# A change to a kernel

A Trainium2 kernel in raw Bass. Each change is traced through the code before it is run; then its result is given, and at the end why.

## The inputs

From the reference program:

~~~python
D_MODEL = 1024
BATCH = 1
SEQ = 256
DEPTH = 1
DEC_BATCH = 8
DEC_SEQ = 4
PAST_LEN = 1024
PAGE_SIZE = 128
M_HEADS = 4
M_DH = D_MODEL // 8
M_WIDTH = M_HEADS * M_DH
M_CHUNK = 64
A_HEADS = 8
A_KV = 2
A_HPG = A_HEADS // A_KV
A_DH = 64
A_WIDTH = A_HEADS * A_DH
CMP_STRIDE = 16
CMP_LEN = 2 * CMP_STRIDE
SEL_LEN = 64
N_SEL = 16
WINDOW = 512
Q_BLOCK = 128
SEL_Q_BLOCK = 64
ROPE_THETA = 500000.0
ROT_DIM = A_DH // 4
ATT_SCALE = A_DH ** -0.5
N_EXPERTS = 32
TOP_K = 4
D_EXPERT = D_MODEL
SWIGLU_LIMIT = 7.0
SWIGLU_ALPHA = 1.702
MOE_BLOCK = 128
EPS = 1e-6
IN_SIZES = (M_WIDTH, M_WIDTH, M_WIDTH, M_WIDTH, M_HEADS, M_HEADS, A_WIDTH, 6 * A_KV * A_DH, 3 * A_HEADS, D_MODEL, D_MODEL)
N_IN = 4 * M_WIDTH + 2 * M_HEADS + A_WIDTH + 6 * A_KV * A_DH + 3 * A_HEADS + 2 * D_MODEL
F_GATE_OFF = 4 * M_WIDTH + M_HEADS
kernel_name = 'hybrid_mlstm_nsa_moe_adaln_step'
~~~

The reference program's inputs, by name, type and shape:

~~~text
x_prompt: float32 [1, 256, 1024]
x_sample: float32 [8, 4, 1024]
cache_nsa_kv: float32 [1, 80, 128, 4, 2, 64]
state_win_kv: float32 [1, 8, 512, 2, 2, 64]
state_mlstm_C: float32 [1, 8, 4, 128, 128]
state_mlstm_n: float32 [1, 8, 4, 128]
state_mlstm_m: float32 [1, 8, 4]
page_table: int32 [8, 8]
c_prompt: float32 [1, 1024]
c_sample: float32 [8, 1024]
w_ada: float32 [1, 1024, 6144]
b_ada: float32 [1, 6144]
g_mix: float32 [1, 1024]
g_ffn: float32 [1, 1024]
w_in: float32 [1, 1024, 5408]
b_in: float32 [1, 5408]
q_norm_g: float32 [1, 64]
k_norm_g: float32 [1, 3, 64]
cmp_pe_k: float32 [1, 32, 64]
cmp_pe_v: float32 [1, 32, 64]
cmp_w_k: float32 [1, 32, 64, 64]
cmp_w_v: float32 [1, 32, 64, 64]
w_up_m: float32 [1, 512, 1024]
w_up_a: float32 [1, 512, 1024]
w_out: float32 [1, 1024, 1024]
w_router: float32 [1, 1024, 32]
b_router: float32 [1, 32]
w_gu: float32 [1, 32, 1024, 2048]
b_gu: float32 [1, 32, 2048]
w_dn: float32 [1, 32, 1024, 1024]
b_dn: float32 [1, 32, 1024]
~~~

## The kernel

This version passes the check below. Parts that the changes do not touch are left out, as marked.

~~~python
import numpy as np
import concourse.bass as bass
from concourse import mybir
from contextlib import ExitStack
F32 = mybir.dt.float32
BF16 = mybir.dt.bfloat16
I32 = mybir.dt.int32
U32 = mybir.dt.uint32
ALU = mybir.AluOpType
ACT = mybir.ActivationFunctionType
AX = mybir.AxisListType
P = 128
# ... lines 13 to 16 left out
TILES = [(0, 128), (128, 128), (256, 32)]
PAST = 1024
PAGE = 128
MH, MD = 4, 128
AH, KV, HPG, DH = 8, 2, 4, 64
# ... lines 22 to 32 left out
ZV, ZI, ZF, ZQ, ZKV, ZG, ZN = 0, 512, 516, 520, 1032, 1800, 1824
ROW_CHUNKS = [(1024, 512, 0), (2048, 512, 512), (2560, 512, 1024), (3072, 288, 1536)]
# ... lines 35 to 40 left out
def constants():
    t = {}
    i = np.arange(P)
    t["ident"] = np.eye(P)
# ... lines 45 to 103 left out
    cols, at = {}, 0
# ... lines 105 to 108 left out
class Steps:
    def __init__(self, eng, own, sem):
        self.eng, self.own, self.sem, self.count = eng, own, sem, {}
    def __call__(self, ins, name=None):
        name = name or self.own
        self.count[name] = self.count.get(name, 0) + 1
        ins.then_inc(self.sem(name), 1)
        self.eng.wait_ge(self.sem(name), self.count[name])
def program(nc, a, outs):
    _, CC = constants()
    ncols = max(e for _, e in CC.values())
# ... lines 120 to 122 left out
    with ctx:
# ... lines 124 to 126 left out
        def sem(name):
            if name not in names:
                names[name] = ctx.enter_context(nc.semaphore(name))
            return names[name]
# ... lines 131 to 136 left out
        def K(name, rows=P, lo=0, hi=None):
            b, e = CC[name]
            return C[0:rows, b + lo:(b + hi if hi is not None else e)]
        at = [NW * WORDS]
        def take(*shape, dt=F32):
            n = int(np.prod(shape))
            words = n if dt != BF16 else (n + 1) // 2
            words += words % 2
            assert at[0] + words <= ARENA, (at[0] + words, ARENA)
            v = arena[:, at[0]:at[0] + words]
            at[0] += words
            if dt != F32:
                v = v.bitcast(dt)
            v = v[:, 0:n]
            if len(shape) == 2:
                v = v.rearrange("p (a b) -> p a b", a=shape[0])
            if len(shape) == 3:
                v = v.rearrange("p (a b c) -> p a b c", a=shape[0], b=shape[1])
            return v
# ... lines 156 to 196 left out
        def left_early(eng, who):
            barriers[who] = barriers.get(who, 0) + 1
            eng.nop().then_inc(sem("stage_left"), 1)
# ... lines 200 to 207 left out
        def chunk_of(tag):
            kind, n = tag[0:2]
            if kind == "ada":
                rows = slice(tag[2] * 512, tag[2] * 512 + 512)
                return kt_(A["w_ada"][0][rows, n * D:(n + 1) * D])
            c, w = (ROW_CHUNKS[n][0], ROW_CHUNKS[n][1]) if kind == "row" else (COL_CHUNKS[n], 512)
            return kt_(w_in[:, c:c + w])
        for tag in [("ada", 0), ("ada", 1)] + STAGE1 + [("col", n) for n in GATE_CHUNKS]:
            for full in ([tag + (0,), tag + (1,)] if tag[0] == "ada" else [tag]):
                chunks.append((full, chunk_of(full)))
        chunks.append((("up_m", 0), kt_(A["w_up_m"][0])))
        chunks.append((("up_a", 0), kt_(A["w_up_a"][0])))
        for n in range(2):
            chunks.append((("out", n), kt_(A["w_out"][0][:, n * 512:(n + 1) * 512])))
        NCHUNK = len(chunks)
        chunk_at = {c[0]: n for n, c in enumerate(chunks)}
        FIRST_UP = chunk_at[("up_m", 0)]
        SPARE = NW + 2
        slots.append(arena[:, mq.offset:mq.offset + WORDS])
        slot_of = [0, 1, 2, 0, SPARE, 1, 2, 0, SPARE, 1, 0, SPARE, 2, 0, 1, 2, 1, 2] + [0, 1, 2, 0, 2] + [0, 1, NW, NW + 1]
        assert len(slot_of) == FIRST_UP + 4
        def before_in_slot(n):
            return [k for k in range(n) if slot_of[k] == slot_of[n]]
        def weights(pe, tag):
            n = chunk_at[tag]
            pe.wait_ge(sem(f"weights_{slot_of[n]}"), 16 * (len(before_in_slot(n)) + 1))
            src = chunks[n][1]
            t, w = src.shape[1], src.shape[2]
            return slots[slot_of[n]][:, 0:t * w].rearrange("p (t n) -> p t n", t=t)
        flat = x.rearrange("p a b -> p (a b)")
        at[0] = AFTER_MQ
        C0h = take(2, 1024)
        n0r = take(P)
        n0s = take(MH, P)
        m0T = take(8)
        GATES = at[0]
        gi, gf, gb, ga_, gM, gnd, gml = (take(NTOK) for _ in range(7))
        gtmp = take(NTOK)
        gws, gwi = take(32), take(32)
        gwc = take(8)
        mfin = take(16)
        moT = take(MH, NTOK)
        HEADS = at[0]
        Cpr = take(2, P)
        npr = take(MH, P)
        aT = take(3, 4)
        ndT = take(3, 4)
        wsT, wiT, wcT = take(4), take(4), take(4)
        wcb = take(32)
        n0T = take(32)
        nqT = take(4)
        WT = take(2, 416)
        STt = take(2, 416)
        vw = take(2, 256)
        wsb = take(2, 8)
        vwb = take(2, 1024)
        numI = take(2, 256)
        hrw = take(2, 384)
        den = take(2, 4)
        HEADS_END = at[0]
        CTh = flat[:, 0:2048].rearrange("p (a b) -> p a b", a=2)
        at[0] = HEADS
        sq = take(512)
        qn = take(2, 512)
        qr = take(2, 512)
        ptc = arena[:, qn.offset:qn.offset + 2 * P].rearrange("p (a b) -> p a b", a=2)
        vc_own = arena[:, qn.offset + 512:qn.offset + 1024]
        rt = take(4, 64)
        rs8 = take(8)
        qg = take(DH)
        kg = take(3, DH)
        pair = take(1024)
        cTp = take(2, 3, P)
        y2c = take(2, 128)
        kcT = take(16)
        vcT = take(16)
        tmpT = take(16)
        vc_heads = take(AH, 16)
        sc_c = take(2, 128)
        idx_f = take(64)
        idx_t = take(64)
        pgf = take(64)
        HEADS_END = max(HEADS_END, at[0])
        at[0] = oT.offset
        rowbias = take(ZN)
        csil = take(8, 32)
        mix_cols = take(3, 8)
        smod = take(2, 8, 9)
        ssum = take(3)
        rstd = take(3)
        assert at[0] <= w2.offset
        krow = arena[:, oT.offset:oT.offset + 768].rearrange("p (a b) -> p a b", a=2)
        at[0] = GATES
        crow = take(D)
        ctmp = take(D)
        rows85 = take(P)
        quarters_of = take(2, 256)
        assert at[0] <= HEADS
        sqs = arena[:, mq.offset:mq.offset + D]
        gffn = pair
        assert mq.offset + WORDS <= n0r.offset
        at[0] = ARENA - 16 * NTOK
        gT = take(16, NTOK)
        mod = arena[:, gT.offset:gT.offset + 4 * D]
        KEPT = ARENA - 16 * NTOK - 348
        assert HEADS_END <= KEPT, (HEADS_END, KEPT)
        at[0] = KEPT
        gt24 = take(3, 24)
        stat = take(4, 16)
        grd = take(4, 3)
        idx_u = take(32, dt=U32)
        pgi = take(64, dt=I32)
        assert at[0] <= ARENA - 16 * NTOK, at[0]
        Su, PTu, ob = (x[:, n, :].rearrange("p (a b) -> p a b", a=2) for n in range(3))
        at[0] = 0
        pt_even = take(8, 1024)
        Ss = take(1056)
        Sw = take(544)
        PTs = take(9, P)
        kc2 = take(2, 64)
        vc2 = take(2, 64)
        t2 = take(P)
        y22 = take(2 * P)
        vcr2 = take(2, P)
        PTc = take(P)
        imp = take(64)
        pnrm = take(64)
        Sc = take(64)
        assert at[0] <= 3 * WORDS
        at[0] = hT.offset
        wn_even = take(2, 4, 256)
        at[0] = BASE
        pts, wns = (pt_even, take(8, 1024)), (wn_even, take(2, 4, 256))
        cT = take(2, 1024)
        ksT = take(2, 1024)
        kwT = cT[:, 0, :].rearrange("p (b n) -> p b n", b=2)
        cTk = (cT, zr[:, 0:2, 0:1024])
        cTs = [c.rearrange("p g (u s) -> p g u s", u=8) for c in cTk]
        PTw = zr[:, 2, 0:640].rearrange("p (t n) -> p t n", t=5)
        imb = take(4, 16)
        st4 = take(16)
        warm = take(2)
        qTr = take(2, 32)
        qrTr = take(2, 32)
        orow = zr[:, 2, 640:896].rearrange("p (r d) -> p r d", r=4)
        blk_max = zr[:, 2, 896:930]
        assert at[0] <= KEPT, at[0]
        def ze(i, n, c, w):
            return zr[0:n, i, c:c + w]
        def kvrows(i, n, kind, g=None):
            c = ZKV + kind * 128
            return ze(i, n, c, 128) if g is None else ze(i, n, c + g * DH, DH)
        ident = K("ident")
        UNITS = [(br, i, g, jp) for br in range(2) for i in range(2) for g in range(2) for jp in range(2)]
        chunk_last = {}
        GATE_GROUPS = [(c, m) for c in GATE_CHUNKS for m in range(4)]
        def quarters(w):
            return [(c0, min(P, w - c0)) for c0 in range(0, w, P)]
        def cols_of(lo, n):
            return b_in[lo:lo + n * P].rearrange("(a p) -> a p", p=P)
        def bc(v, n):
            return v.partition_broadcast(n)
        NEAR = CC["eps"][1]
        first = [(crow[0:1, :], A["c_prompt"]), (crow[1:9, :], A["c_sample"]), (C[:, 0:NEAR], A["tables"][:, 0:NEAR])]
        rows_in = [(x[:, 0, :], A["x_prompt"][0][0:128]), (x[:, 1, :], A["x_prompt"][0][128:256]),
                   (x[0:32, 2, :], A["x_sample"].rearrange("b t d -> (b t) d"))]
# ... lines 374 to 384 left out
        for kind, name in enumerate(("cmp_w_k", "cmp_w_v")):
            src = A[name][0].rearrange("(h u r) d e -> r h d u e", h=2, r=2)
            for par in range(2):
                for half in range(2):
                    further.append((w2[par * DH:(par + 1) * DH, kind, :, half * DH:(half + 1) * DH], src[par, half]))
        L1_FIRST, L1_SMALL = len(first), len(small)
        def view_at(v_, *shape):
            o = v_.offset
# ... lines 393 to 396 left out
        at[0] = BASE
# ... lines 398 to 408 left out
        at[0] = w2.offset
        gate1 = take(2, D)
        assert at[0] <= BASE
        at[0] = 5 * WORDS
# ... lines 413 to 417 left out
        at[0] = 38400
# ... lines 419 to 439 left out
        at[0] = 41000
        bias3 = take(3 * D, dt=BF16)
        assert at[0] <= gT.offset
        at[0] = gT.offset + 8 * NTOK
# ... lines 444 to 450 left out
        at[0] = NE * WORDS
# ... lines 452 to 457 left out
        at[0] = after_small
# ... lines 459 to 467 left out
        at[0] = gT.offset
        first_parts = take(3, D, dt=BF16)
        assert at[0] <= gT.offset + 8 * NTOK
        at[0] = scale2.offset + D
# ... lines 472 to 482 left out
        def pe_late(pe, mm, tr, col_chunk, used):
# ... lines 484 to 503 left out
            def turn_rows(k, half):
# ... lines 505 to 508 left out
                for j in range(4):
                    last = tr(b[:, j * n:(j + 1) * n], h2[0:n, i, (4 * half + j) * P:(4 * half + j + 1) * P])
# ... lines 511 to 522 left out
            def unread(count):
                n = len(tags["s"])
                pe.wait_ge(sem("s_drained"), n - 3)
                for _ in range(count):
                    mm(bank_s[n % 4][:, :], ident, C[:, 0:512], True, True)
            def unread_last(count):
                pe.wait_ge(sem("s_drained"), len(tags["s"]))
                for _ in range(count):
                    mm(bank_s[2][:, :], ident, C[:, 0:512], True, True)
# ... lines 532 to 583 left out
            def turn(bank, rows, per):
                for j in range(4):
                    c = j // per * per * P + j % per
                    last = tr(ebank(bank)[:, j * P:(j + 1) * P], rows[:, c:c + (P - 1) * per + 1:per])
# ... lines 588 to 599 left out
            def pe_block(e):
# ... lines 601 to 632 left out
                for c in range(2):
                    if c == 1:
                        pe.wait_ge(sem("gated_ready"), e + 1)
                        for i, (o, n) in enumerate(TILES):
                            last = tr(ebank(6)[:, o:o + n], goh[0:n, i, :])
# ... lines 638 to 720 left out
        def ve_late(ve, v, got, copy, tt, ts, stt, red, recip):
# ... lines 722 to 815 left out
            for name in ("gu_drained", "y_drained", "sum_drained"):
                ve.nop().then_inc(sem(name), 1)
# ... lines 818 to 927 left out
        def se_late(se, act, got):
# ... lines 929 to 958 left out
            se.nop().then_inc(sem("spread_turned"), 1)
# ... lines 960 to 1076 left out
        def _(pe):
            def mm(out, l, r, first, last):
                return pe.matmul(out, l, r, start=first, stop=last)
            def tr(out, in_):
                n = in_.shape[0]
                return pe.transpose(out, in_, ident[0:n, 0:n])
# ... lines 1083 to 1087 left out
            for t in range(8):
                last = tr(b[:, t * 9:t * 9 + 9], crow[0:9, t * P:(t + 1) * P])
            filled("v", last)
            for i, (o, n) in enumerate(TILES):
                pe.wait_ge(sem("x_normed"), i + 1)
                for half in range(2):
                    b = fill(pe, "s", ("hT", i, half))
                    for j in range(4):
                        last = tr(b[:, j * n:(j + 1) * n], x[0:n, i, (4 * half + j) * P:(4 * half + j + 1) * P])
# ... lines 1097 to 1113 left out
            def ada_turn(part):
                after(pe, "v", ("ada", part))
                b = fill(pe, "v", ("adaT", part))
                for a_ in range(2):
                    last = tr(b[:, a_ * P:(a_ + 1) * P], quarters_of[:, part, a_ * P:(a_ + 1) * P])
# ... lines 1119 to 1123 left out
            filled("s", tr(b[:, 0:85], rows85[0:85, :]))
# ... lines 1125 to 1159 left out
            def gate_groups(count):
                for _ in range(count):
                    col_group(*next(groups))
            def turn_tile(i):
                o, n = TILES[i]
                pe.wait_ge(sem("q_rows"), i + 1)
                for name, src in (("q", qn), ("qr", qr)):
                    b = fill(pe, "s", (name, i))
                    for j in range(4):
                        last = tr(b[:, j * n:(j + 1) * n], src[0:n, i % 2, j * P:(j + 1) * P])
# ... lines 1170 to 1172 left out
                tr(b[:, 0:n], kvrows(i, n, 2))
                filled("s", tr(b[:, n:2 * n], kvrows(i, n, 4)))
            def prompt_out(i):
                pe.wait_ge(sem("cmp_probs"), i + 1)
                b = fill(pe, "s", ("pc", i))
                filled("s", tr(b[:, 0:P], sc_c[:, i, :]))
# ... lines 1179 to 1190 left out
            for name, c in (("gi", ZI), ("gf", ZF)):
                b = fill(pe, "v", name)
                for i, (o, n) in enumerate(TILES):
                    last = tr(b[0:4, o:o + n], ze(i, n, c, 4))
# ... lines 1195 to 1204 left out
            for kp in range(4):
                c = (kp % 2) * 512 + (kp // 2) * P
                last = tr(b[:, kp * P:(kp + 1) * P], pair[:, c:c + P])
# ... lines 1208 to 1211 left out
            for kind in range(2):
                for u in range(8):
                    last = mm(b[:, kind * 48:kind * 48 + 48], w2[:, kind, u, :], cTp[:, kind, :, u:P:8], u == 0, u == 7)
# ... lines 1215 to 1221 left out
            filled("v", tr(b[:, 0:P], vc_heads.rearrange("p h n -> p (h n)")))
# ... lines 1223 to 1240 left out
            filled("v", tr(b[:, 0:32], n0r[0:32, :]))
# ... lines 1242 to 1244 left out
            for i, (o, n) in enumerate(TILES):
                tr(b[0:n, i * 4:i * 4 + 4], ga_[0:4, o:o + n])
                tr(b[0:n, 12 + i * 4:16 + i * 4], gnd[0:4, o:o + n])
            tr(b[0:32, 24:28], gws[0:4, :])
            tr(b[0:32, 28:32], gwi[0:4, :])
            filled("v", tr(b[0:8, 32:36], gwc[0:4, :]))
# ... lines 1251 to 1255 left out
            for h in range(MH):
                q_, k_ = mq[:, h, :], mq[:, 4 + h, :]
                b = fill(pe, "v", ("krow", h))
                for i, (o, n) in enumerate(TILES):
                    last = tr(b[0:n, o:o + P], k_[:, o:o + n])
# ... lines 1261 to 1269 left out
                for half in range(2):
                    b = fill(pe, "s", ("CT", h, half))
                    for j in range(4):
                        bb = half * 4 + j
                        last = tr(b[:, j * P:(j + 1) * P], C0h[:, h % 2, bb * P:(bb + 1) * P])
# ... lines 1275 to 1279 left out
                v_ = [ze(i, n, ZV + h * MD, MD) for i, (o, n) in enumerate(TILES)]
                mm(b[:, 0:128], S_[:, 0:128], v_[0], True, True)
                mm(b[:, 128:129], S_[:, 0:128], one, True, True)
                mm(b[:, 129:257], S_[:, 128:256], v_[0], True, False)
                mm(b[:, 129:257], S_[:, 256:384], v_[1], False, True)
                mm(b[:, 257:258], S_[:, 128:256], one, True, False)
                mm(b[:, 257:258], S_[:, 256:384], one, False, True)
                mm(b[0:32, 258:386], S_[0:32, 384:416], v_[2], True, True)
                filled("v", mm(b[0:32, 386:387], S_[0:32, 384:416], one[0:32, :], True, True))
                after(pe, "s", ("CT", h, 1))
                b = fill(pe, "v", ("numI", h))
                for j in range(2):
                    for c in range(4):
                        bb = 4 * j + c
                        mm(b[32 * c:32 * c + 32, j * P:(j + 1) * P], q_[:, 256:288], CTh[:, h % 2, bb * P:(bb + 1) * P], True, True)
                filled("v", mm(b[0:32, 256:264], q_[:, 256:288], n0T[:, h:32:4], True, True))
                gate_groups(HEAD_GATES[h][1])
                pe.wait_ge(sem("inter_rows"), h + 1)
                b = fill(pe, "v", ("numIT", h))
                mm(b[0:32, 0:128], K("own_batch", P, 0, 32), numI[:, h % 2, 0:128], True, False)
                filled("v", mm(b[0:32, 0:128], K("own_batch", P, 32, 64), numI[:, h % 2, 128:256], False, True))
                gate_groups(HEAD_GATES[h][2])
                pe.wait_ge(sem("state_ops"), h + 1)
                kr = krow[:, h % 2, :]
                b = fill(pe, "v", ("Cp", h))
                mm(b[:, 0:128], vw[:, h % 2, 0:128], kr[:, 0:128], True, False)
                mm(b[:, 0:128], vw[:, h % 2, 128:256], kr[:, 128:256], False, True)
                mm(b[0:1, 128:256], WT[:, h % 2, 255:256], kr[:, 0:128], True, False)
                filled("v", mm(b[0:1, 128:256], WT[:, h % 2, 383:384], kr[:, 128:256], False, True))
                for half in range(2):
                    b = fill(pe, "v", ("Cs", h, half))
                    for j in range(4):
                        bb = half * 4 + j
                        last = mm(b[:, j * P:(j + 1) * P], vwb[0:32, h % 2, bb * P:(bb + 1) * P], kr[0:32, 256:384], True, True)
                    filled("v", last)
                b = fill(pe, "v", ("ns", h))
                filled("v", mm(b[0:8, 0:128], wsb[0:32, h % 2, :], kr[0:32, 256:384], True, True))
                gate_groups(HEAD_GATES[h][3])
                pe.wait_ge(sem("head_rows"), h + 1)
                b = fill(pe, "v", ("hmT", h))
                for i, (o, n) in enumerate(TILES):
                    last = tr(b[:, o:o + n], hrw[0:n, h % 2, o:o + P])
                filled("v", last)
                gate_groups(HEAD_GATES[h][4])
            def scores(u):
                br, i, g, jp = UNITS[u]
                keys = (kselT, kwinT)[br]
                nk = (i + 1) * P
                b = fill(pe, "v", ("sc", u))
                gp = slice(g * DH, (g + 1) * DH)
                for hh in range(2):
                    last = mm(b[:, hh * nk:(hh + 1) * nk], qrT[gp, 2 * jp + hh, i * P:(i + 1) * P], keys[gp, 0:nk], True, True)
                filled("v", last)
            assert next(groups, None) is None
            def turned(u):
                br, i, g, jp = UNITS[u]
                nt = i + 1
                pe.wait_ge(sem("probs"), 2 * (u + 1))
                b = fill(pe, "s", ("pt", u))
                for m in range(2 * nt):
                    last = tr(b[:, m * P:(m + 1) * P], Su[:, u % 2, m * P:(m + 1) * P])
                filled("s", last)
            def weighted(u):
                br, i, g, jp = UNITS[u]
                nt = i + 1
                after(pe, "s", ("pt", u))
                b = fill(pe, "v", ("pv", u))
                for hh in range(2):
                    for t in range(nt):
                        m = hh * nt + t
                        last = mm(b[:, hh * DH:(hh + 1) * DH], PTu[:, u % 2, m * P:(m + 1) * P], kvrows(t, P, 3 + 2 * br, g), t == 0, t == nt - 1)
                filled("v", last)
            unit_steps = iter(range(len(UNITS) + 2))
            def unit():
                k = next(unit_steps, None)
                if k is not None:
                    if k < len(UNITS):
                        scores(k)
                    if 0 <= k - 1 < len(UNITS):
                        turned(k - 1)
                    if k >= 2:
                        weighted(k - 2)
            barrier(pe, "pe")
            def rows_of(r):
                return [pts[r % 2][:, m, :].rearrange("p (r c) -> p r c", r=2) for m in range(8)]
            def turn(r, part):
                tv = rows_of(r)
                for m2, kind in turned_groups(r, part):
                    pe.wait_ge(sem(f"cache_rows_{r % 2}_{m2}"), 32 * (r // 2 + 1))
                    ring = "vs"[kind]
# ... lines 1370 to 1379 stand in the diff
                for q4 in quads:
                    b = fill(pe, "s", ("ks", r, q4))
                    for q in range(4):
                        m, par = (4 * q4 + q) // 2, q % 2
                        last = tr(b[:, q * P:(q + 1) * P], tv[m][:, par, 2 * P:3 * P])
                    filled("s", last)
            def compress(r, kind):
                after(pe, "vs"[kind], ("cT", r, kind, 3))
                b = fill(pe, "v", ("cmp_s", r, kind))
                for u in range(8):
                    last = mm(b[:, 0:2 * P], w2[:, kind, u, :], cTk[kind][:, :, u * P:(u + 1) * P], u == 0, u == 7)
                filled("v", last)
            def window(r):
                pe.wait_ge(sem(f"win_rows_{r % 2}"), 32 * (r // 2 + 1))
                for q2 in range(2):
                    b = fill(pe, "s", ("kw", r, q2))
                    for q in range(4):
                        last = tr(b[:, q * P:(q + 1) * P], wns[r % 2][:, q2, q, 0:P])
                    filled("s", last)
            def norm(r):
                pe.wait_ge(sem("kc_squared"), 2 + r)
                b = fill(pe, "s", ("kc_mean", r))
                filled("s", mm(b[:, 0:P], K("half_mean"), t2[:, :], True, True))
            def near(r):
                window(r)
                keys(r, (0, 1, 2))
            def rows(r):
                pe.wait_ge(sem("vc_shifted"), r + 1)
                b = fill(pe, "v", ("vc_rows", r))
                for b2 in range(2):
                    last = tr(b[0:NC_S, b2 * P:(b2 + 1) * P], vc2[:, b2, 0:NC_S])
                filled("v", last)
            def four(tag, width, lhs, rhs):
                b = fill(pe, "v", tag)
                for c in range(4):
                    b2, g = c // 2, c % 2
                    gp = slice(g * DH, (g + 1) * DH)
                    last = mm(b[32 * c:32 * c + 32, 0:width], lhs(gp, b2), rhs(gp, b2), True, True)
                filled("v", last)
            up_steps = iter(range(8))
            def up(r, count):
                if r < 3:
                    return
                for _ in range(count):
                    m = next(up_steps)
                    if m == 0:
                        cur["up"] = weights(pe, ("up_m", 0))
                    b = fill(pe, "v", ("up_m", m))
                    for t in range(4):
                        last = mm(b[:, 0:NTOK], cur["up"][:, t, m * P:(m + 1) * P], hmT[:, t, :], t == 0, t == 3)
                    filled("v", last)
                    if m == 7:
                        used(("up_m", 0), "v")
            def score(r):
                pe.wait_ge(sem("kc_ready"), 2 + r)
                four(("sc_c", r), NC_S, lambda gp, b2: qTr[gp, b2, :], lambda gp, b2: kc2[gp, b2, 0:NC_S])
                four(("sc_n", r), 32, lambda gp, b2: qrTr[gp, b2, :], lambda gp, b2: kselT[gp, 256:288])
                keys(r, (3,))
                after(pe, "s", ("kw", r, 1))
                four(("sc_w", r), 512, lambda gp, b2: qrTr[gp, b2, :], lambda gp, b2: kwT[gp, b2, :])
                four(("sc_v", r), 32, lambda gp, b2: qrTr[gp, b2, :], lambda gp, b2: kwinT[gp, 256:288])
            def pick(r):
                pe.wait_ge(sem("cmp_norm"), r + 1)
                b = fill(pe, "v", ("imp", r))
                filled("v", mm(b[:, 0:NC_S], K("head_sum"), pnrm[:, 0:NC_S], True, True))
                b = fill(pe, "s", ("PTc", r))
                filled("s", tr(b[0:NC_S, 0:P], pnrm[:, 0:NC_S]))
            def spans(r):
                for half in range(2):
                    after(pe, "s", ("ks", r, 2 + half))
                    four(("sc_s", r, half), 512, lambda gp, b2: qrTr[gp, b2, :],
                         lambda gp, b2: ksT[gp, b2, half * 512:(half + 1) * 512])
            def recent(r):
                after(pe, "s", ("PTc", r))
                b = fill(pe, "v", ("o_c", r))
                for c in range(4):
                    b2, g = c // 2, c % 2
                    last = mm(b[32 * c:32 * c + 32, 0:DH], PTc[0:NC_S, 32 * c:32 * c + 32], vcr2[0:NC_S, b2, g * DH:(g + 1) * DH], True, True)
                filled("v", last)
                pe.wait_ge(sem("win_probs"), r + 1)
                b = fill(pe, "s", ("PTw", r))
                for t in range(4):
                    last = tr(b[:, t * P:(t + 1) * P], Sw[:, t * P:(t + 1) * P])
                filled("s", last)
                b = fill(pe, "s", ("PTv", r))
                filled("s", tr(b[0:32, 0:P], Sw[:, 512:544]))
# ... lines 1466 to 1477 left out
            def select(r):
                tv = rows_of(r)
                for half in range(2):
                    pe.wait_ge(sem("sel_probs"), 2 * r + half + 1)
                    b = fill(pe, "s", ("PTs", r, half))
                    for t in range(4):
                        last = tr(b[:, t * P:(t + 1) * P], Ss[:, (half * 4 + t) * P:(half * 4 + t + 1) * P])
                    filled("s", last)
                b = fill(pe, "s", ("PTn", r))
                filled("s", tr(b[0:32, 0:P], Ss[:, 1024:1056]))
                b = fill(pe, "v", ("o_s", r))
                for t in range(8):
                    if t % 4 == 0:
                        after(pe, "s", ("PTs", r, t // 4))
                    for c in range(4):
                        b2, g = c // 2, c % 2
                        v_ = tv[4 * b2 + t // 2][:, t % 2, 3 * P + g * DH:3 * P + (g + 1) * DH]
                        mm(b[32 * c:32 * c + 32, 0:DH], PTs[:, t, 32 * c:32 * c + 32], v_, t == 0, False)
# ... lines 1496 to 1506 left out
            for r in range(4):
                last = tr(b[0:DH, r * P:(r + 1) * P], orow[:, r, :])
            filled("v", last)
            pe.wait_ge(sem("prompt_out"), 1)
            for i in range(2):
                b = fill(pe, "s", ("oT", i))
                for t in range(4):
                    last = tr(b[:, t * P:(t + 1) * P], ob[:, i, t * P:(t + 1) * P])
                filled("s", last)
            barrier(pe, "pe")
            pe_late(pe, mm, tr, col_chunk, used)
# ... lines 1518 to 1522 left out
        def _(ve):
            v = Steps(ve, "vector_step", sem)
# ... lines 1525 to 1561 left out
            def row_chunk(c):
                _, w_, zc = ROW_CHUNKS[c]
# ... lines 1564 to 1688 left out
            v(ve.nop(), "mod_ready")
# ... lines 1690 to 1701 left out
            for g in range(2):
                for kind, dst in ((0, kcT), (1, vcT)):
                    c = kind * 48 + g * 16
                    copy(y2c[0:64, kind, 0:16], b[64:128, c:c + 16])
                    tt(dst[g * DH:(g + 1) * DH, 0:NC_P], b[0:64, c:c + NC_P], y2c[0:64, kind, 1:16], add,
                       VD if (g, kind) == (1, 1) else None)
# ... lines 1708 to 1713 left out
            v(ve.nop(), "kc_var")
# ... lines 1715 to 1742 left out
            v(ve.nop(), "mod_ready")
# ... lines 1744 to 1756 left out
            for h in range(MH):
# ... lines 1758 to 1784 left out
                v(ve.nop(), "inter_rows")
# ... lines 1786 to 1795 left out
                v(ve.nop(), "head_rows")
# ... lines 1797 to 1816 left out
                v(ve.nop(), "new_state")
# ... lines 1818 to 1857 left out
            def turn(r, part):
                for m2 in [m2 for m2, kind in turned_groups(r, part) if kind == 0]:
                    b = got(("cT", r, 0, m2))
                    for g in range(2):
                        copy(cTs[0][:, g, :, m2 * 32:(m2 + 1) * 32], b[:, g * 256:(g + 1) * 256].rearrange("p (s u) -> p u s", u=8),
                             VD if g else None)
            def compress(r, kind):
                dst = (kc2, vc2)[kind]
                b = got(("cmp_s", r, kind))
                if kind == 0:
# ... lines 1868 to 1876 left out
                ts(dst, dst, pebc[:, kind:kind + 1], add, name="vc_shifted" if kind else None)
                if kind == 0:
# ... lines 1879 to 1935 left out
            def up(r, count):
                if r == 3:
                    for _ in range(count):
# ... lines 1939 to 1952 left out
            def select(r):
# ... lines 1954 to 1956 left out
                v(ve.nop(), "round_out")
# ... lines 1958 to 1961 left out
            v(ve.nop(), "prompt_out")
# ... lines 1963 to 1972 left out
        def _(se):
            s = Steps(se, "scalar_step", sem)
# ... lines 1975 to 2004 left out
            def gate_groups(count):
                for _ in range(count):
# ... lines 2007 to 2043 left out
            for kind in range(2):
                for g in range(2):
                    for par in range(2):
                        c = (2 * kind + par) * P
                        act(cTp[par * DH:(par + 1) * DH, kind, g, :], b[g * DH:(g + 1) * DH, c:c + P], ACT.Copy,
                            SD if (kind, g, par) == (1, 1, 1) else None)
# ... lines 2050 to 2093 left out
                    act(PTu[:, u % 2, 0:w], b[:, 0:w], ACT.Copy, SD)
            def unit_exps():
                u = next(exp_steps, len(UNITS))
                if u < len(UNITS):
                    exps(u)
            barrier(se, "se")
            def turn(r, part):
                for m2 in [m2 for m2, kind in turned_groups(r, part) if kind == 1]:
                    b = got(("cT", r, 1, m2))
                    for g in range(2):
                        act(cTs[1][:, g, :, m2 * 32:(m2 + 1) * 32], b[:, g * 256:(g + 1) * 256].rearrange("p (s u) -> p u s", u=8),
                            ACT.Copy, SD if g else None)
            def rows(r):
                pass
            def spans(r):
                pass
            def selected_exps(r):
                for half, hi in ((0, 512), (1, 1056)):
                    cs = slice(512 * half, hi)
                    after(se, "v", ("sc_s", r, half))
                    act(Ss[:, cs], Ss[:, cs], ACT.Exp, "sel_probs", bias=st4[:, 1:2], scale=SCALE, accum_out=st4[:, 5 + 2 * half:6 + 2 * half])
            def recent_out(r):
                if r < 3:
                    selected_exps(r)
            def keys(r, quads):
                for q4 in quads:
                    b = got(("ks", r, q4))
                    act(ksT[:, q4 // 2, (q4 % 2) * 512:(q4 % 2) * 512 + 512], b[:, :], ACT.Copy, SD)
            def compress(r, kind):
                if kind == 1:
                    act(warm[0:1, 0:1], K("one", 1), ACT.Sqrt)
            def window(r):
                for q2 in range(2):
                    b = got(("kw", r, q2))
                    act(kwT[:, q2, :], b[:, :], ACT.Copy, SD)
            def norm(r):
                b = got(("kc_mean", r))
                act(t2, b[:, 0:P], ACT.Sqrt, SD, bias=K("eps"))
            def near(r):
                window(r)
                act(warm[0:1, 1:2], K("one", 1), ACT.Exp)
                keys(r, (0,))
            def score(r):
                se.wait_ge(sem("cmp_max"), r + 1)
                act(Sc[:, 0:NC_S], Sc[:, 0:NC_S], ACT.Exp, "cmp_exp", bias=st4[:, 0:1], scale=SCALE, accum_out=st4[:, 4:5])
                keys(r, (1, 2, 3))
            def pick(r):
                b = got(("PTc", r))
                act(PTc[0:NC_S, :], b[0:NC_S, 0:P], ACT.Copy, SD)
                se.wait_ge(sem("win_max"), r + 1)
                act(Sw[:, :], Sw[:, :], ACT.Exp, "win_probs", bias=st4[:, 2:3], scale=SCALE, accum_out=st4[:, 6:7])
            def recent(r):
                b = got(("PTw", r))
                act(PTw[:, 0:4, :], b[:, :].rearrange("p (t n) -> p t n", t=4), ACT.Copy, SD)
                b = got(("PTv", r))
                act(PTw[0:32, 4, :], b[0:32, 0:P], ACT.Copy, SD)
                if r == 3:
                    selected_exps(r)
            def select(r):
                for half in range(2):
                    b = got(("PTs", r, half))
                    act(PTs[:, 4 * half:4 * half + 4, :], b[:, :].rearrange("p (t n) -> p t n", t=4), ACT.Copy, SD)
                b = got(("PTn", r))
                act(PTs[0:32, 8, :], b[0:32, 0:P], ACT.Copy, SD)
            def between(r):
                unit_turned()
                unit_exps()
            rounds(turn, near, compress, norm, rows, score, pick, spans, recent, recent_out, select, between)
            for i in range(2):
                b = got(("oT", i))
                act(oT[:, :, i * P:(i + 1) * P], b[:, :].rearrange("p (t n) -> p t n", t=4), ACT.Copy, SD)
            barrier(se, "se")
            se_late(se, act, got)
        @block.gpsimd
        def _(pool):
            def dma(out, in_, name, tiny=False):
                pool.dma_start(out, in_, allow_slow_non_contiguous=tiny).then_inc(sem(name), 16)
            rows = A["cache_nsa_kv"][0].rearrange("n (q r) a g d -> (n q) (r a g d)", r=2)
            def cache_rows(r):
                for m in range(8):
                    pool.indirect_dma_start(out=pts[r % 2][:, m, :], out_offset=None, in_=rows,
                                            in_offset=bass.IndirectOffsetOnAxis(idx_u[:, 8 * r + m:8 * r + m + 1], 0)
                                            ).then_inc(sem(f"cache_rows_{r % 2}_{m // 2}"), 16)
            def window_rows(r):
                for b2 in range(2):
                    dma(wns[r % 2][:, b2, :, :], A["state_win_kv"][0][2 * r + b2].rearrange("(c p) a g d -> p c (a g d)", p=P),
                        f"win_rows_{r % 2}")
            def state_in(h):
                dma(C0h[:, h % 2, :].rearrange("p (b k) -> p b k", b=DB), A["state_mlstm_C"][0][:, h].rearrange("b v k -> v b k"), f"state_C_{h % 2}")
            def store_mod(part):
                src = mod[:, (part - 2) * D:part * D]
                dma(mod_dram[0:1, part * D:(part + 2) * D], src[0:1, :], "mod_stored")
                for t in range(DT):
                    dma(mod_dram[1:, part * D:(part + 2) * D].rearrange("(b t) n -> t b n", t=DT)[t], src[1:9, :], "mod_stored")
            for o_, i_ in rows_in:
                dma(o_, i_, "x_loaded")
            for o_, i_ in small:
                dma(o_, i_, "small_loads")
            pool.wait_ge(sem("h_even"), 2)
            for o_, i_ in further:
                dma(o_, i_, "further_loads")
            for m in range(3):
                dma(kg[:, m, :], bc(A["k_norm_g"][0][m], P), "norm_rows")
            dma(qg, bc(A["q_norm_g"][0], P), "norm_rows")
            dma(pgi[0:1, :], A["page_table"].rearrange("(a b) n -> a (b n)", a=1), "page_table_loaded")
            dma(m0T[0:4, :], A["state_mlstm_m"][0].rearrange("b h -> h b"), "state_small", True)
            dma(n0r[0:32, :], A["state_mlstm_n"][0].rearrange("b h k -> (b h) k"), "state_small")
            dma(n0s[0:8, :, :], A["state_mlstm_n"][0], "state_small")
            for i in range(2):
                pool.wait_ge(sem("kv_rows"), i + 1)
                dma(kv_prompt[0][0, i * P:(i + 1) * P].rearrange("t a g d -> t (a g d)"), zr[:, i, ZKV:ZKV + 512], "kv_stored")
                dma(win_prompt[0][0, i * P:(i + 1) * P].rearrange("t a g d -> t (a g d)"), zr[:, i, ZKV + 512:ZKV + 768], "kv_stored")
            pool.wait_ge(sem("kv_stored"), 64)
            dma(pair, kv_prompt[0][0].rearrange("(p r) a g d -> p (r a g d)", r=2), "pair_rows")
            pool.wait_ge(sem("mod_ready"), 1)
            state_in(0)
            state_in(1)
            store_mod(4)
            pool.wait_ge(sem("mod_ready"), 2)
            store_mod(2)
            dma(win_sample[0][:, 0:WIN - DT], A["state_win_kv"][0][:, DT:WIN], "window_moved")
            for h in range(2, MH):
                pool.wait_ge(sem(f"state_stored_{h % 2}"), 32)
                state_in(h)
            left_early(pool, "pool")
            pool.wait_ge(sem("cache_index"), 1)
            ring, k = chunk_last[("col", GATE_CHUNKS[-2])]
            pool.wait_ge(sem(f"{ring}_filled"), k)
            cache_rows(0)
            ring, k = chunk_last[("col", GATE_CHUNKS[-1])]
            pool.wait_ge(sem(f"{ring}_filled"), k)
            window_rows(0)
            joined(pool, "pool")
            for hb in range(2):
                pool.wait_ge(sem(f"state_stored_{hb}"), 64)
            pool.wait_ge(sem("rows_stored"), 16 * 4)
            for r in range(1, 4):
                pool.wait_ge(sem("v_filled"), tags["v"].index(("cT", r - 1, 0, 3)) + 1)
                cache_rows(r)
                window_rows(r)
            pool.wait_ge(sem("window_moved"), 16)
            barrier(pool, "pool")
            pool_late(pool, dma)
        @block.sync
        def _(sp):
            for o_, i_ in first:
                sp.dma_start(o_, i_).then_inc(sem("first_loads"), 16)
            def load(n):
                tag, src = chunks[n]
                if before_in_slot(n):
                    ring, k = chunk_last[chunks[before_in_slot(n)[-1]][0]]
                    sp.wait_ge(sem(f"{ring}_filled"), k)
                t, w = src.shape[1], src.shape[2]
                sp.dma_start(slots[slot_of[n]][:, 0:t * w].rearrange("p (t n) -> p t n", t=t), src).then_inc(sem(f"weights_{slot_of[n]}"), 16)
            n1 = chunk_at[("col", GATE_CHUNKS[0])]
            for n in range(n1):
                if n == 4:
                    sp.wait_ge(sem("rms"), 3)
                load(n)
                if n == 4:
                    for o_, i_ in row_bias:
                        sp.dma_start(o_, i_).then_inc(sem("row_bias"), 16)
            def out_of(out, in_, name, tiny=False):
                sp.dma_start(out, in_, allow_slow_non_contiguous=tiny).then_inc(sem(name), 16)
            for n in range(n1, n1 + 3):
                load(n)
            sp.wait_ge(sem("branch_gates_ready"), 3)
            out_of(gate_dram, gt24[0:32, 2, :], "gates_stored")
            sp.wait_ge(sem("kv_rows"), 3)
            out_of(kv_sample[0].rearrange("b t a g d -> (b t) (a g d)"), zr[0:32, 2, ZKV:ZKV + 512], "sample_rows_stored")
            ws_ = win_sample[0][:, WIN - DT:WIN].rearrange("b t a g d -> b t (a g d)")
            for bb in range(DB):
                out_of(ws_[bb], zr[bb * DT:(bb + 1) * DT, 2, ZKV + 512:ZKV + 768], "sample_rows_stored")
            sp.wait_ge(sem("gates_stored"), 16)
            sp.wait_ge(sem("gates_cleared"), 1)
            for r in range(4):
                for c in range(4):
                    b_ = 2 * r + c // 2
                    g = c % 2
                    src = gate_dram[b_ * DT:(b_ + 1) * DT, g * HPG * 3:(g + 1) * HPG * 3].rearrange("t (j k) -> j t k", k=3)
                    out_of(grd[32 * c:32 * c + 16, r, :], src, "round_gates")
            load(n1 + 3)
            store_state(sp, out_of, 0)
            store_state(sp, out_of, 1)
            load(n1 + 4)
            store_state(sp, out_of, 2)
            sp.wait_ge(sem("m_final"), 1)
            out_of(m_prompt[0].rearrange("b h -> h b"), mfin[0:4, 0:1], "rows_stored", True)
            out_of(m_sample[0].rearrange("b h -> h b"), mfin[0:4, 1:9], "rows_stored", True)
            store_state(sp, out_of, 3)
            out_of(n_prompt[0], npr[0:1, :, :], "rows_stored")
            out_of(n_sample[0], n0s[0:8, :, :], "rows_stored")
            barrier(sp, "sp")
            sp.wait_ge(sem("rows_stored"), 16 * 4)
            for hb in range(2):
                sp.wait_ge(sem(f"state_stored_{hb}"), 64)
            sp.wait_ge(sem("sample_rows_stored"), 16 * (DB + 1))
            sp.wait_ge(sem("v_filled"), tags["v"].index(("o_s", 2)) + 1)
            for n in range(FIRST_UP, FIRST_UP + 2):
                load(n)
            barrier(sp, "sp")
            n1 = FIRST_UP + 2
            for n in range(n1, NCHUNK):
                load(n)
            sp_late(sp)
_OUTS = [((1, SEQ, D), "y_prompt"), ((DB, DT, D), "y_sample"),
         ((1, 1, SEQ, 4, KV, DH), "kv_prompt"), ((1, DB, DT, 4, KV, DH), "kv_sample"),
         ((1, 1, SEQ, 2, KV, DH), "win_prompt"), ((1, DB, WIN, 2, KV, DH), "win_sample"),
         ((1, 1, MH, MD, MD), "C_prompt"), ((1, 1, MH, MD), "n_prompt"), ((1, 1, MH), "m_prompt"),
         ((1, DB, MH, MD, MD), "C_sample"), ((1, DB, MH, MD), "n_sample"), ((1, DB, MH), "m_sample")]
def kernel(**inputs):
    import concourse.bacc as _bacc
    from concourse.bass_utils import run_bass_kernel_spmd as _run
    nc = _bacc.Bacc("TRN2", target_bir_lowering=False, num_devices=1)
    arrays = {"in_" + k: np.ascontiguousarray(v) for k, v in inputs.items()}
    arrays["in_tables"] = constants()[0]
    args = {k[3:]: nc.dram_tensor(k, v.shape, mybir.dt.from_np(v.dtype), kind="ExternalInput").ap()
            for k, v in arrays.items()}
    outs = [nc.dram_tensor("out_" + name, shape, F32, kind="ExternalOutput").ap() for shape, name in _OUTS]
    program(nc, args, outs)
    r = _run(nc, [arrays], core_ids=[0])
    return tuple(r.results[0]["out_" + name] for _, name in _OUTS)
~~~

## The check

Each version is built for the chip and then run in the instruction-level simulator with its race detector on. The run must end, and the outputs must be finite and agree with the reference within bounds. A version can fail by a data race, a semaphore race, a deadlock, NaN or inf, wrong values, a read of memory that it has not written, or a refusal by the build. The simulator fills memory that was never written with NaN and refuses most reads of bytes that still belong to an earlier tile.

## Change 1, to the kernel above

~~~diff
--- before.py
+++ after.py
@@ -1370,10 +1370,8 @@
                     b = fill(pe, ring, ("cT", r, kind, m2))
                     for g in range(2):
                         for q in range(2):
-                            for par in range(2):
-                                c = kind * P + g * DH
-                                last = mm(b[par * DH:(par + 1) * DH, (2 * g + q) * P:(2 * g + q + 1) * P],
-                                          tv[2 * m2 + q][:, par, c:c + DH], ident, True, True)
+                            c = kind * P + g * DH
+                            last = tr(b[:, (2 * g + q) * P:(2 * g + q + 1) * P], tv[2 * m2 + q][:, :, c:c + DH])
                     filled(ring, last)
             def keys(r, quads):
                 tv = rows_of(r)
~~~

### Trace

1. The diff has one hunk, in the tensor-engine `turn(r, part)`. For each (`m2`, `kind`), `g` and `q`, it replaces two `mm` calls (par 0 and 1, 64 output partitions each) with one `tr` over `tv[2 * m2 + q][:, :, c:c + DH]`, writing all 128 partitions of the same 128 columns of `b`. The buffers involved are `pts[r % 2]`, `ident`, and one bank of ring "v" or "s". The semaphores `cache_rows_*` and the ring fills keep their lines; no tag or name is new.

2. Is the new source the same bytes? `rows_of` gives `pts[r % 2][:, m, :]` with 1024 words viewed as `p (r c)`, r=2, so each `tv[m]` is [128, 2, 512]. For kind 0, g 0, c = 0 and the slice is words 0..63 and 512..575. For kind 0, g 1, c = 64: 64..127 and 576..639. For kind 1, g 1, c = 192: 192..255 and 704..767, the last trip. The old pair read the same two runs with par 0 and 1. The bytes match, and dim 0 is still the partition dimension.

3. Does the row order change? The old write put par 0 at `b[0:64]` and par 1 at `b[64:128]`. The new operand's free dimensions are [2, 64] with steps 512 and 1, so column par*64 + d becomes output row par*64 + d. Each output column is a page-row partition through `ident`. Row 70 is par 1, d 6 in both versions. The values agree.

4. Does the output fit? (2g + q) runs 0, 1, 2, 3, giving columns 0:128, 128:256, 256:384 and 384:512. That is 512 fp32, exactly 2048 bytes and one bank. Every row and column is written before the readers, which are `copy(cTs[0]...)` on the vector engine and `act(cTs[1]...)` on the scalar engine, each taking g * 256 to g * 256 + 256. No unwritten word is left.

5. Can clearing the written bits hurt a neighbour? The Trainium skill's PSUM page says a matmul with `first_mm` clears bits, not data, over its bank and the quadrants written. All four groups are single writes with nothing accumulated, so the data of earlier columns stays. The same page calls several 128x128 transposes packed into one bank fine for this reason.

6. Is the operand legal? `tr` takes n = in_.shape[0] = 128 and passes `ident[0:128, 0:128]`. The stationary side has 2 * 64 = 128 columns, the full array, and K = 128. Input and output are fp32: `pts` is arena storage taken with the default dtype and `b` is used as fp32. The skill's PSUM page lets transposes write the input dtype, and fp32 fits here. The half-word pairing warning concerns 1- and 2-byte elements only.

7. Could the three-dimensional shape be refused? The engine's operand is a start address with several step/count pairs, so [partition, 2, 64] is encodable; the step of 512 elements is far below the 16-bit limit. `compress` already gives a three-dimensional moving operand, `cTk[kind][:, :, u * P:(u + 1) * P]`, against a flat `b[:, 0:2 * P]`, so a differing dimension count is accepted for that operand. No printed call gives `transpose` a three-dimensional input, and the Trainium skill does not say what the builder checks there. This stays a residual doubt about the build.

8. Does ordering move? The rows wait is `pe.wait_ge(sem(f"cache_rows_{r % 2}_{m2}"), 32 * (r // 2 + 1))`. Each m2 covers m = 2*m2 and 2*m2+1, two DMAs of 16: 32 for r = 0 and 1, 64 for r = 2 and 3. The new reads touch `tv[2 * m2]` and `tv[2 * m2 + 1]`, for m2 = 0 tiles 0 and 1, for m2 = 3 tiles 6 and 7. They are covered.

9. Does the completion signal still cover all four writes? `last` ends as the g = 1, q = 1 transpose, and `filled(ring, last)` increments once per bank. The tensor-engine page says matmuls complete in program order, and a transpose is a matmul with the transpose mode on, so the count covers earlier columns. The gpsimd wait for `("cT", r - 1, 0, 3)` uses tag indexes, and there is still one `fill` per (m2, kind). No count shifts.

10. Precision: the old product with the identity and the new pass-through deliver the same fp32 elements, with no rounding worse than before.

11. Weighing: no data, semaphore or bank fault appears. The riskiest access is the three-dimensional input of `tr`; its element order is closed by step 3 and its size by step 6, with a build refusal as the remaining possibility. The forecast is a pass.

Verdict before the run: it passes the check (chance of passing: 82 in 100).

### Result

The version was refused by the build.

~~~text
AssertionError: matmul: the stationary operand (lhsT) lowers to [[47396, 128], [512, 2], [1, 64]], which must be a [K, M] pattern with exactly one free dimension (got 3 dims including the partition dim); slice or rearrange lhsT so its free dims merge (the compiler back end: "RHS AP can only have one free dimension")
  line 1501, in _: rounds(turn, near, compress, norm, rows, score, pick, spans, recent, recent_out, select, between)
  line 693, in rounds: turn(0, 0)
  line 1374, in turn: last = tr(b[:, (2 * g + q) * P:(2 * g + q + 1) * P], tv[2 * m2 + q][:, :, c:c + DH])
  line 1082, in tr: return pe.transpose(out, in_, ident[0:n, 0:n])
~~~

## Trying a fix

The message rejects the stationary operand of `tr`, reached from `turn(0, 0)`. Of its pattern, 47396 and 128 are the partition pair; [512, 2] and [1, 64] are the free dimensions that `tv[2 * m2 + q][:, :, c:c + DH]` leaves. Two runs of 64 words that start 512 apart cannot merge into one step. Step 7 left this shape as a doubt and compared it with `cTk`, a moving operand. A repair needs one run of 128 columns per transpose. At a fixed `par`, both groups lie together in `kind * P:(kind + 1) * P`, as `keys` already takes its rows. Output partitions then hold g*64 + d instead of par*64 + d, so both readers must place each 64-partition half, as the `cTp` loop does. This keeps four transposes per bank and leaves the gathered layout alone.

~~~diff
--- before.py
+++ after.py
@@ -1369,8 +1369,7 @@
                     ring = "vs"[kind]
                     b = fill(pe, ring, ("cT", r, kind, m2))
-                    for g in range(2):
+                    for par in range(2):
                         for q in range(2):
-                            c = kind * P + g * DH
-                            last = tr(b[:, (2 * g + q) * P:(2 * g + q + 1) * P], tv[2 * m2 + q][:, :, c:c + DH])
+                            last = tr(b[:, (2 * par + q) * P:(2 * par + q + 1) * P], tv[2 * m2 + q][:, par, kind * P:(kind + 1) * P])
                     filled(ring, last)
             def keys(r, quads):
@@ -1858,6 +1857,8 @@
                     b = got(("cT", r, 0, m2))
                     for g in range(2):
-                        copy(cTs[0][:, g, :, m2 * 32:(m2 + 1) * 32], b[:, g * 256:(g + 1) * 256].rearrange("p (s u) -> p u s", u=8),
-                             VD if g else None)
+                        for par in range(2):
+                            copy(cTs[0][par * DH:(par + 1) * DH, g, :, m2 * 32:(m2 + 1) * 32],
+                                 b[g * DH:(g + 1) * DH, par * 256:(par + 1) * 256].rearrange("p (s u) -> p u s", u=8),
+                                 VD if (g, par) == (1, 1) else None)
             def compress(r, kind):
                 dst = (kc2, vc2)[kind]
@@ -2100,6 +2101,8 @@
                     b = got(("cT", r, 1, m2))
                     for g in range(2):
-                        act(cTs[1][:, g, :, m2 * 32:(m2 + 1) * 32], b[:, g * 256:(g + 1) * 256].rearrange("p (s u) -> p u s", u=8),
-                            ACT.Copy, SD if g else None)
+                        for par in range(2):
+                            act(cTs[1][par * DH:(par + 1) * DH, g, :, m2 * 32:(m2 + 1) * 32],
+                                b[g * DH:(g + 1) * DH, par * 256:(par + 1) * 256].rearrange("p (s u) -> p u s", u=8),
+                                ACT.Copy, SD if (g, par) == (1, 1) else None)
             def rows(r):
                 pass
~~~

Each transpose now takes 128 adjacent words, the operand form `keys` builds. The four copies per bank cover both groups and both parities, so `compress` finds the old `cTs` layout. Only the last copy signals `VD` or `SD`, so each bank still drains once. The new risks are the copies between partition halves, for which `cTp` and `y2c` are precedents, and the left-out bodies of `copy` and `act`, which likely wait on unnamed steps. A pass is likely. Chance of passing: 91 in 100.

The patched version passed the check.

The run confirms that the build accepts the one-run operands and that both readers still produce correct outputs; the patched version was not run on a chip. The patch cures the fault for the check and keeps four transposes per bank. One run of 128 columns was not the only possible repair: the removed `mm` calls, with 64 columns each, also have a single free dimension, but going back to them would undo the merge. The patch gives up whole-width reader copies: each bank now takes four copies of 64 partitions instead of two of 128. That an unnamed `copy` or `act` waits on its own step, and that `VD` and `SD` signal a drain, was guessed from left-out lines.

## Why change 1 failed

The builder's message gives the deciding rule: a stationary operand has one free dimension, and in a transpose the data is that operand. Two free dimensions like these, [512, 2] and [1, 64], merge only where the outer step equals the inner count times the inner step, here 64. Before the change, `[:, par, c:c + DH]` fixed `par` in each `mm`, so the same data, stationary there too, lowered to one run.

On a chip. The build refuses this version, so no program exists and nothing reaches a chip.

The trace in hindsight. Step 7 went wrong. It took "[partition, 2, 64] is encodable" as near enough to legal, then leaned on `cTk[kind][:, :, u * P:(u + 1) * P]`. The stationary operand of that same `compress` call, `w2[:, kind, u, :]`, has one free dimension, so the example says nothing about `lhsT`. Step 6 had already placed the new slice on the stationary side and counted 2 * 64 = 128 columns, but never asked whether the two free dimensions merge.

The printed code gave hints: the removed `mm` calls split by `par`, and `tr(b[:, 0:P], vc_heads.rearrange("p h n -> p (h n)"))` flattens its input first. The strided `rows[:, c:c + (P - 1) * per + 1:per]` is also a single free dimension. Step 7 named the builder's check as a doubt, yet step 11 still forecast a pass.

The byte ranges, the row order, the bank total and the wait counts of steps 2, 3, 4 and 8 recount correctly; they do not bear on the refusal.

To carry over. When a change gives a matmul or a transpose a new stationary operand, as merging several into one does, write out the steps and counts of the stationary operand, which for a transpose is its data input, and check that its free dimensions merge into one. A multi-dimensional moving operand elsewhere is no precedent for it.
